# A change to a kernel

A Trainium2 kernel in raw Bass. Each change is traced through the code before it is run; then its result is given, and at the end why.

## The inputs

From the reference program:

~~~python
D_MODEL = 1024
BATCH = 1
SEQ = 512
DEPTH = 1
N_MIXERS = 2
N_HYENA_LAYERS = (DEPTH + N_MIXERS - 1) // N_MIXERS
N_NA_LAYERS = DEPTH // N_MIXERS
GRID_W = 64
RMS_EPS = 1e-6
HY_SHORT_CONV = 3
HY_EMB_DIM = 33
HY_N_BANDS = (HY_EMB_DIM - 1) // 2
HY_FILTER_WIDTH = 64
HY_FAST_DECAY_PCT = 0.3
HY_SLOW_DECAY_PCT = 1.5
HY_DECAY_TARGET = 1e-2
NA_HEADS = 16
NA_HEAD_DIM = D_MODEL // NA_HEADS
NA_KH = 8
NA_KW = 16
FFN_HIDDEN = -(-8 * D_MODEL // (3 * 256)) * 256
DEPTH_2 = 2
CHUNK = 64
N_MEM = 256
A_GROUPS = 4
A_GROUP_DIM = 128
A_WIDTH = A_GROUPS * A_GROUP_DIM
A_BLOCK = 128
FOX_HEADS = 8
FOX_HEAD_DIM = 64
FOX_WIDTH = FOX_HEADS * FOX_HEAD_DIM
Q_BLOCK = 128
POOL_WINDOWS = (2, 4, 8, 16)
POOL_GROUP_DIM = 128
POOL_WIDTH = len(POOL_WINDOWS) * POOL_GROUP_DIM
CONV_WIDTH = 512
CONV_K = 3
MIX_WIDTH = 1024
EVEN_IN = 2 * A_WIDTH + 3 * FOX_WIDTH + FOX_HEADS
ODD_IN = POOL_WIDTH + 3 * CONV_WIDTH
XA_HEADS = 4
XA_HEAD_DIM = 128
XA_WIDTH = XA_HEADS * XA_HEAD_DIM
def setup_inputs(seed=0):
    out = dict(first_inputs(seed))
    for name, value in second_inputs(seed + 1).items():
        if name != "x":
            out[name + "_2"] = value
    return out
def setup_inputs(seed=0):
    import zlib
    import numpy as np
    out = dict(_drawn_inputs(seed))
    spreads = {}
    factors = {'norm_ffn': 2.74,
     'hy_f_b1': 8.0,
     'hy_f_b2': 8.0,
     'hy_f_b3': 8.0,
     'hy_f_freq': 8.0,
     'g_xa_2': 8.0,
     'g_mem_2': 5.503,
     'xa_gq_2': 8.0,
     'xa_gk_2': 8.0,
     'e_g_qn_2': 6.017,
     'e_g_kn_2': 5.236,
     'o_s_pool_2': 2.932}
    for name, (base, spread) in spreads.items():
        noise = np.random.default_rng([zlib.crc32(name.encode()), seed]).standard_normal(out[name].shape)
        drawn = base * np.exp(spread * noise) if base else spread * noise
        out[name] = __import__('jax').numpy.asarray(drawn.astype(out[name].dtype))
    for name, factor in factors.items():
        out[name] = (out[name] * factor).astype(out[name].dtype)
    return out
~~~

## The kernel

This version passes the check below. Parts that the changes do not touch are left out, as marked.

~~~python
import math
from contextlib import ExitStack, contextmanager
import numpy as np
import concourse.bass as bass
from concourse import mybir
P = 128
T = 512
D = 1024
KT = D // P
TT = T // P
FF = -(-(8 * D) // (3 * 256)) * 256
FT = FF // P
# ... lines 13 to 18 left out
HEADS, HD = 8, 64
XH, XD = 4, 128
CH = 64
MIXED_AT = 58 * 1024
TWO_PI = (6.28125, 1.9340515136718750e-3, 1.2556659146e-6)
PI_BELOW = 3.1415925
NF = 2 * T
HALF = D // 2
# ... lines 27 to 31 left out
def param_columns():
    col, at = {}, 0
# ... lines 34 to 81 left out
def fox_vector_steps():
# ... lines 83 to 89 left out
    for p in range(PAIRS):
        for qt in range(TT):
            if p + 1 < PAIRS:
                scores(p + 1, qt)
            elif waiting:
                order.append(waiting.pop())
# ... lines 96 to 100 left out
class Count:
    def __init__(self, sem, step=1):
        self.sem, self.step, self.n, self.i, self.per = sem, step, 0, None, 0
    def value(self, back=0):
        v = self.step * (self.n - back)
        return v if self.i is None else self.i * (self.step * self.per) + v
    def next(self, k=1):
        self.n += k
        return self.value()
# ... lines 110 to 119 left out
def build(nc, ins, out):
# ... lines 121 to 127 left out
    def at(name, shape, dtype=F32, offset=None):
        size = 4 * int(np.prod(shape[1:]))
        if offset is None:
            offset = base[0]
            base[0] = -(-(offset + size) // 32) * 32
        assert offset + size <= END, name
        return nc.alloc_sbuf_tensor_at(name, list(shape), dtype, offset=offset)
# ... lines 135 to 141 left out
    x_at = base[0]
# ... lines 143 to 160 left out
    def par(name, k=0, rows=P):
        return param[0:rows, COL[name] + k:COL[name] + k + 1]
# ... lines 163 to 170 left out
    put, _ = area()
# ... lines 172 to 187 left out
    s_hi = put("s_hi", [P, TT, HALF], F32R)
    s_lo = put("s_lo", [P, TT, HALF], F32R)
# ... lines 190 to 193 left out
    late_h, _ = area(h3_at)
    odd_part = late_h("odd_part", [P, 2, HALF])
    prod = late_h("prod", [P, 2, HALF])
    g_pm = at("g_pm", [P, 2, 2, 2, HALF], offset=tmp_at)
    padded, _ = area(tmp_at)
    zbuf = [padded(f"zpad{j}", [P, T + 2]) for j in range(2)]
    tap_abs = tmp[3:5]
    net, _ = area(zpad_at)
    window = [net(f"window{j}", [P, HALF]) for j in range(2)]
    tap0 = net("tap0", [P, HALF])
    feat = net("feat", [33, T])
    fw1 = net("fw1", [33, 64])
    fw2 = net("fw2", [64, 64])
    fw3 = net("fw3", [64, 64])
# ... lines 208 to 213 stand in the diff
        y_lo_at = start + 8 * 4 * HALF
        y_hi.append(at(f"y_hi{half}", [P, 8, HALF], F32R, offset=start))
        y_lo.append(at(f"y_lo{half}", [P, 8, HALF], F32R, offset=y_lo_at))
        y_raw.append(at(f"y_raw{half}", [P, 8, HALF], offset=y_lo_at))
    put, _ = area()
# ... lines 219 to 223 left out
    late, _ = area()
# ... lines 225 to 231 left out
    late, _ = area(v_at)
    q_raw = late("q_raw", [P, TT, T])
# ... lines 234 to 241 left out
    late, _ = area(pos[0] + 8192)
# ... lines 243 to 245 left out
    late, _ = area(pos[0] + 16384 + 8192)
    k_raw = late("k_raw", [P, TT, T])
    ye_hi = put("ye_hi", [P, KT, T], F32R)
    ye_lo = put("ye_lo", [P, KT, T], F32R)
    late, _ = area(tmp_at)
# ... lines 251 to 255 left out
    late, _ = area(a_at)
# ... lines 257 to 284 left out
    late_x, _ = area(mem_at)
    xo_hi = late_x("xo_hi", [P, XH, T], F32R)
    xo_lo = late_x("xo_lo", [P, XH, T], F32R)
    put, _ = area()
# ... lines 289 to 293 left out
    put, _ = area(region + MIXED_AT)
# ... lines 295 to 297 left out
    acc = ctx.enter_context(nc.psum_tensor("acc", [P, 4, 512], F32))
    aux = ctx.enter_context(nc.psum_tensor("aux", [P, 4, 512], F32))
    def sem(name):
        return ctx.enter_context(nc.semaphore(name))
    raw_ready = [sem(f"raw_ready{s}") for s in range(2)]
    raw_clear = sem("raw_clear")
    w_hi_ready = sem("w_hi_ready")
    w_lo_ready = sem("w_lo_ready")
    w_passed = sem("w_passed")
    acc_ready = sem("acc_ready")
    acc_free = sem("acc_free")
    aux_ready = sem("aux_ready")
    aux_free = sem("aux_free")
    act_input = sem("act_input")
# ... lines 312 to 318 stand in the diff
    y_hi_ready = sem("y_hi_ready")
    y_lo_ready = sem("y_lo_ready")
    pool_step = sem("pool_step")
    sq_ready = sem("sq_ready")
# ... lines 323 to 325 left out
    in_x = [sem(f"in_x{j}") for j in range(4)]
    in_ident, in_const, in_filter = sem("in_ident"), sem("in_const"), sem("in_filter")
    in_gain, in_param = sem("in_gain"), sem("in_param")
    in_half = [sem(f"in_half{h}") for h in range(2)]
# ... lines 330 to 336 stand in the diff
    FOX_BLOCK = 18 + FT + 12 + 11 + 2
    CROSS_BLOCKS = [FOX_BLOCK + 2, FOX_BLOCK + 2 + 8 + FT + 12 + 8 + 4]
    n_blocks = [0]
    block_outs = []
    mark, acc_mark = {}, {}
# ... lines 342 to 368 left out
    def _(pe):
        lo_seen, acc_freed, aux_freed = Count(w_lo_ready), Count(acc_free), Count(aux_free)
        inputs, squares, scaled = Count(pe_input), Count(sq_ready), Count(probs_scaled)
        n_acc, n_aux, scores = [0], [0], [0]
        def block_done(outs):
            block_outs.append(outs + scores[0] if outs else 0)
            if outs:
                scores[0] = 0
        def open_acc(name=None):
            acc_mark[name] = n_acc[0]
            if n_acc[0] >= 4:
                pe.wait_ge(acc_free, acc_freed.next())
            n_acc[0] += 1
            return acc[:, (n_acc[0] - 1) % 4, :]
        def open_aux(name=None):
            if n_aux[0] >= 4:
                pe.wait_ge(aux_free, aux_freed.next())
            mark[name] = n_aux[0]
            n_aux[0] += 1
            return aux[:, (n_aux[0] - 1) % 4, :]
        def aux_result(name):
            pe.wait_ge(aux_free, mark[name] + 1)
# ... lines 391 to 402 left out
        def acc_result(name):
            pe.wait_ge(acc_free, acc_mark[name] + 1)
        def wide_block(r_hi, r_lo, kt=KT, outs=2, between=None, wait_from=KT, n=T, rows=P, name=None,
                       inside=None, each=None):
            wh, wl = block_in(kt, rows * outs, whole=kt * rows * outs <= HALF_BLK)
            for o in range(outs):
# ... lines 409 to 421 left out
                last.then_inc(acc_ready, 1)
# ... lines 423 to 425 left out
        def token_blocks(l_hi, l_lo, tiles, name=None, between=None, inside=None):
            banks = []
            for b in range(2):
                wh, wl = block_in(4, 512)
                for t in range(tiles):
# ... lines 431 to 434 left out
                    for k in range(4):
                        if t == 0 and k == 2:
                            second_half()
                        ts = slice(t * P, (t + 1) * P)
                        last = exact(banks[t], l_hi[:, 4 * b + k, ts], l_lo[:, 4 * b + k, ts], wh[:, k, :], wl[:, k, :],
                                     b == 0 and k == 0, b == 1 and k == 3)
                    if b == 1:
                        last.then_inc(acc_ready, 1)
# ... lines 443 to 447 left out
        def stats(sums=sumsq, wait=True):
            if wait:
                pe.wait_ge(acc_free, n_acc[0] - 2)
            bank = open_aux("stats")
            nc.tensor.matmul(bank, ones[:, :], sums[:, :], start=True, stop=True).then_inc(aux_ready, 1)
        def stats_columns(*sums):
            bank = open_aux("stats_columns")
            for j, s in enumerate(sums):
                for t in range(TT):
# ... lines 457 to 468 stand in the diff
        def out_projection(r_hi, r_lo, ready=0, after_first=None):
            for j in range(4):
                wide_block(r_hi, r_lo, wait_from=ready if j == 0 else KT)
# ... lines 472 to 497 left out
        def taps(half, n):
# ... lines 499 to 502 left out
            for r in range(2):
# ... lines 504 to 507 left out
                nc.tensor.matmul(bank, h3[:, n * P:(n + 1) * P], f_wout[:, r, :], start=True, stop=True)\
                    .then_inc(aux_ready, 3 if last_taps and r else 1)
# ... lines 510 to 519 left out
        def signal(half):
            for t in range(TT):
                par, j = t // 2, t % 2
                transposes(("s", half, t), [s_t[:, 4 * half + ct, 256 * j:256 * (j + 1)]
                                            .rearrange("c (n two) -> c two n", two=2)[:, par, :] for ct in range(4)])
        def tap_norms():
# ... lines 526 to 533 left out
            last.then_inc(aux_ready, 4)
        def forward(what, half, f, in_acc):
            for par in range(2):
                for trig in range(2):
                    name = (what, half, f, 2 * par + trig)
# ... lines 539 to 545 stand in the diff
                        last = exact(bank, fwd_hi[:, n, cs], fwd_lo[:, n, cs], r_hi[:, n, :], r_lo[:, n, :],
                                     n == 2 * par, n == 2 * par + 1)
                    last.then_inc(acc_ready if in_acc else aux_ready, 1)
        def inverse(half, in_acc):
            banks = [open_acc(("y", half, ct)) if in_acc else open_aux(("y", half, ct)) for ct in range(4)]
            for j in range(2):
                pe.wait_ge(y_lo_ready, 2 * (2 * half + j + 1))
                for ct in range(4):
                    cs = slice(ct * P, (ct + 1) * P)
                    for odd in range(2):
                        ns = slice(256 * odd, 256 * (odd + 1))
                        for t in (j, 2 + j):
                            last = exact(banks[ct][:, ns], y_hi[half][:, 4 * odd + t, cs], y_lo[half][:, 4 * odd + t, cs],
                                         inv_hi[:, t, ns], inv_lo[:, t, ns], t == 0 and not odd, t == 3 and odd == 1)
                    if j == 1:
                        last.then_inc(acc_ready if in_acc else aux_ready, 1)
        pe.wait_ge(acc_free, 12)
        signal(0)
        fwd_hi, fwd_lo = block_in(TT, 512, whole=True)
        pe.wait_ge(eo_ready, 2 * TT)
        forward("G", 0, 0, True)
        tap_norms()
# ... lines 568 to 589 stand in the diff
            pe.wait_ge(acc_free, first + k + 1)
            transposes(("out", k), [x[:, k, t * P:(t + 1) * P] for t in range(TT)])
        def swiglu(last=False):
            wide_block(a_hi, a_lo, inside=stats, wait_from=0)
# ... lines 594 to 599 left out
            h_in, first = [0], n_acc[0]
            for pair in range(4):
                banks = []
                for k0, k1 in DOWN:
                    wh, wl = block_in(k1 - k0, 256)
                    for o in range(2):
# ... lines 606 to 618 left out
                        if k1 == FT:
                            mm.then_inc(acc_ready, 1)
# ... lines 621 to 629 left out
        def even_sums():
            pe.wait_ge(acc_free, n_acc[0] - 2)
            stats_columns(sumsq, tmp[4])
        def even_roots():
            operand()
            for first in (40, 44):
# ... lines 636 to 639 left out
                last.then_inc(aux_ready, 1)
        def gmlp(g):
# ... lines 642 to 645 left out
            last.then_inc(aux_ready, 1)
        def gmlps():
            operand()
            pe.wait_ge(g_scaled, TT)
            for g in range(4):
                gmlp(g)
        wide_block(a_hi, a_lo, inside=even_sums, wait_from=0)
# ... lines 653 to 655 left out
        token_blocks(a_hi, a_lo, TT, name="g")
        wh, wl = block_in(KT, 8, whole=True)
        bank = open_acc("f")
        open_acc("f spare")
        for k in range(KT):
            last = exact(bank[0:8, :], wh[:, k, :], wl[:, k, :], a_hi[:, k, :], a_lo[:, k, :], k == 0, k == KT - 1)
        last.then_inc(acc_ready, 2)
# ... lines 663 to 669 stand in the diff
        token_blocks(a_hi, a_lo, TT, name="v", between=lambda: head_transposes("k", k_raw))
        operand()
        aux_result(("k", PAIRS - 1))
        assert n_acc[0] % 2 == 0
        def mixed_values(p):
# ... lines 675 to 688 left out
            last.then_inc(aux_ready, 1)
        for what, p, qt in FOX_PE:
            n = P * (qt + 1)
            if what == "S":
# ... lines 693 to 695 left out
                for l, r in ((q_hi, k_hi), (q_hi, k_lo), (q_lo, k_hi)):
                    for j in range(2):
                        rows = slice(HD * j, HD * (j + 1))
                        nc.tensor.matmul(banks[j][:, 0:n], l[rows, p, qt * P:(qt + 1) * P], r[rows, p, 0:n],
                                         start=l is q_hi and r is k_hi, stop=False)
                for j in range(2):
                    h, rows = 2 * p + j, slice(HD * j, HD * j + 40)
                    nc.tensor.matmul(banks[j][:, 0:n], sel_r[rows, h:h + 1].to_broadcast([40, P]), decay_r[rows, 0:n],
                                     start=False, stop=False)
                for j in range(2):
                    nc.tensor.matmul(banks[j][:, n - 2 * P:n], ident_r[:, :], mask_r if qt else mask_0,
                                     start=False, stop=True)                        .then_inc(acc_ready, 1)
            elif what == "T":
                pe.wait_ge(probs_scaled, scaled.next(2))
# ... lines 710 to 718 left out
        banks = [open_acc(("mixed", o)) for o in range(2)]
# ... lines 720 to 730 left out
        for o in range(2):
            cs, k = slice(o * P, (o + 1) * P), KT - 1
            exact(banks[o], wh[:, k, cs], wl[:, k, cs], ye_hi[:, k, :], ye_lo[:, k, :], False, True).then_inc(acc_ready, 1)
        block_done(2)
        memory_transposes(0)
        for _ in range(3):
            wide_block(ye_hi, ye_lo)
        def cross(layer):
# ... lines 739 to 742 left out
            def query_columns(first):
# ... lines 744 to 753 left out
                last.then_inc(aux_ready, 1)
            def scores_of(h):
                acc_result((("query", layer, h // 2), h % 2))
                for j in range(2):
# ... lines 758 to 763 left out
                    last.then_inc(acc_ready, 1)
            def turn(h):
                pe.wait_ge(probs_scaled, scaled.next())
# ... lines 767 to 769 left out
            def mix(h):
# ... lines 771 to 778 left out
                last.then_inc(aux_ready, 1)
# ... lines 780 to 816 left out
        wide_block(a_hi, a_lo, inside=stats, wait_from=0)
# ... lines 818 to 831 left out
        swiglu(last=True)
    @block.vector
    def _(dve):
        V = nc.vector
        acc_done, acc_read = Count(acc_ready), Count(acc_free)
        aux_done, aux_read = Count(aux_ready), Count(aux_free)
        to_act, from_act, to_pe, steps = Count(act_input), Count(act_result), Count(pe_input), Count(dve_step)
        n_acc, n_aux = [0], [0]
# ... lines 840 to 845 left out
        def signal_with(ins, counter):
# ... lines 847 to 849 left out
        def step(ins):
            signal_with(ins, steps)
            settle()
        def for_act(ins):
            signal_with(ins, to_act)
# ... lines 855 to 858 left out
        def take_acc():
            settle()
            dve.wait_ge(acc_ready, acc_done.next())
            n_acc[0] += 1
            return acc[:, (n_acc[0] - 1) % 4, :]
        def free_acc(ins, again=False):
            signal_with(ins, acc_read)
            if again:
                settle()
        def take_aux():
            settle()
            dve.wait_ge(aux_ready, aux_done.next())
            n_aux[0] += 1
            return aux[:, (n_aux[0] - 1) % 4, :]
        def free_aux(ins, again=False):
            signal_with(ins, aux_read)
            if again:
                settle()
        def inverse_root(dst, src, n, scratch, psum, eps):
            half, t = scratch
            first = V.tensor_scalar(half, src, 0.5 / n, 0.5 * eps, ALU.mult, ALU.add)
# ... lines 880 to 897 left out
        def halve(hi, lo, src, last=for_pe):
# ... lines 899 to 910 left out
        def add_square(k, sums, square, last=None):
# ... lines 912 to 916 left out
        def residual(next_gain, after_second=None):
            add = lambda k, bank: V.tensor_tensor(x[:, k, :], x[:, k, :], bank, ALU.add)
            normed_sum(add, next_gain, after_second)
        def normed_sum(add, next_gain, after_second=None):
# ... lines 921 to 935 left out
        for k in range(KT):
            bank, gain = take_aux(), par("norm_mix", k)
            acted()
            for_pe(V.scalar_tensor_tensor(a_lo[:, k, :], bank, gain, a_hi[:, k, :].bitcast(F32), ALU.mult, ALU.subtract))
# ... lines 940 to 954 stand in the diff
        conv_bias = small[:, 104:128]
        step(V.tensor_tensor(conv_bias, conv_weight(0), conv_weight(1), ALU.add))
        step(V.tensor_tensor(conv_bias, conv_bias, conv_weight(2), ALU.add))
        step(V.tensor_tensor(conv_bias, conv_bias, param[:, COL["hy_b_in"]:COL["hy_b_in"] + 24], ALU.mult))
# ... lines 959 to 975 left out
        def taps(half, n):
# ... lines 977 to 982 left out
            if half:
                dve.wait_ge(eo_ready, 2 * (n + 1))
# ... lines 985 to 991 left out
        for b in range(12):
            j, part = b // 3, b % 3
# ... lines 994 to 1001 left out
        def take_four(in_acc):
            settle()
            done, count = (acc_done, n_acc) if in_acc else (aux_done, n_aux)
            dve.wait_ge(done.sem, done.next(4))
# ... lines 1006 to 1008 left out
        def free_four(ins, in_acc):
            freed = acc_read if in_acc else aux_read
            ins.then_inc(freed.sem, 4)
            freed.next(4)
            newest[0] = freed
# ... lines 1014 to 1020 stand in the diff
            V.tensor_tensor(g_pm[:, f, 1, :, :], banks[:, 0:2, :], odd_part[:, :, :], ALU.subtract)
            free_four(V.tensor_tensor(g_pm[:, f, 0, :, :], banks[:, 0:2, :], odd_part[:, :, :], ALU.add), in_acc)
        def both(bank):
            return bank.to_broadcast([P, 2, HALF])
        def signal_sums(in_acc, last=for_act):
            banks = take_four(in_acc)
            acted()
# ... lines 1028 to 1037 stand in the diff
                step(V.tensor_tensor(banks[:, b:b + 2, :], both(banks[:, b + 1:b + 2, :]), g, ALU.mult))
# ... lines 1039 to 1044 stand in the diff
            free_four(V.tensor_tensor(raw[:, 6 + f, :], banks[:, 0, :], prod[:, 1, :], ALU.subtract), in_acc)
        def by_parity(ap):
            return ap.rearrange("p (n two) -> p two n", two=2)
        def gated(half, ct, in_acc):
            k = 4 * half + ct
            bank = (take_acc() if in_acc else take_aux()).rearrange("p (two n) -> p two n", two=2)
            step(V.scalar_tensor_tensor(bank, bank, small[:, 32 + k:33 + k], by_parity(s_t[:, k, :]), ALU.mult, ALU.add))
            (free_acc if in_acc else free_aux)(V.tensor_tensor(by_parity(s_t[:, k, :]), bank, by_parity(x0[:, k, :]), ALU.mult))
# ... lines 1053 to 1055 left out
            halve(c_hi[:, k, :], c_lo[:, k, :], s_t[:, k, :])
        signal(0)
        norms = take_four(False)[:, 3, 0:8]
        free_four(V.reciprocal(small[:, 32:40], norms), False)
# ... lines 1060 to 1084 stand in the diff
                   lambda k: ("norm_ffn", k))
        def hidden_pair(first):
            for j in range(2):
                free_acc(V.tensor_tensor(tmp[j][:, :], take_acc(), rstd[:, :], ALU.mult))
# ... lines 1089 to 1124 left out
        for j, ins in enumerate(newton(small[:, 40:48], small[:, 60:68], small[:, 68:76])):
# ... lines 1126 to 1146 left out
        dve.wait_ge(acc_free, acc_read.value())
# ... lines 1148 to 1150 left out
        ins = V.tensor_tensor(gate[:, :], f_bank[0:8, :], rstd[0:8, :], ALU.mult)
        ins.then_inc(acc_free, 2)
# ... lines 1153 to 1166 left out
        def spatial_gate(g):
            bank = take_aux()
            step(V.scalar_tensor_tensor(bank.rearrange("p (n t) -> p n t", n=TT), bank.rearrange("p (n t) -> p n t", n=TT),
                                        par("e_g_v_2", g), bs_bc[:, g:g + 1, :].to_broadcast([P, TT, P]), ALU.mult, ALU.add))
            free_aux(V.tensor_tensor(u_t[:, g, :], bank, u_t[:, g, :], ALU.mult), again=True)
        def spatial_low(g):
            acted()
# ... lines 1174 to 1185 stand in the diff
            by_time = row_sums[:, cs].rearrange("p (t h) -> p t h", h=HEADS)
            step(V.scalar_tensor_tensor(by_time, by_time, 1.0 / HD,
# ... lines 1188 to 1196 stand in the diff
                acted()
                free_aux(V.scalar_tensor_tensor(lo[:, i, :], bank, gain, hi[:, i, :].bitcast(F32), ALU.mult, ALU.subtract))
        step(V.tensor_scalar(small[:, 1:2], par("e_g_qn_2"), HD ** -0.5, None, ALU.mult))
        spatial_gate(0)
# ... lines 1201 to 1223 left out
        def next_aux():
            dve.wait_ge(aux_ready, aux_done.next())
# ... lines 1226 to 1228 left out
        for what, p, qt in FOX_DVE + [("O", PAIRS - 1, 0)]:
            n = P * (qt + 1)
            if what == "S":
                dve.wait_ge(acc_ready, acc_done.next(2))
# ... lines 1233 to 1237 left out
            elif what == "R":
                dve.wait_ge(acc_free, exp_done[p, qt])
# ... lines 1240 to 1265 left out
        def cross(layer):
# ... lines 1267 to 1277 left out
            for m in range(2):
                scale = small[:, 32 + 4 * m:36 + 4 * m].rearrange("p (h one) -> p h one", one=1).to_broadcast([P, XH, P])
# ... lines 1280 to 1313 left out
            def inverse(h):
                dve.wait_ge(acc_free, exp_done[h])
                i = 4 * (h % 3)
                signal_with(V.reciprocal(small[:, 76 + i:80 + i], small[:, 8 + i:12 + i]), inverted)
# ... lines 1318 to 1420 left out
    def _(act):
        S = nc.scalar
        evac, results, steps, inputs = Count(acc_free), Count(act_result), Count(act_step), Count(act_input)
        outs_done, passed = Count(acc_ready), Count(w_passed)
        raw = [Count(r, 16) for r in raw_ready]
        n_split = [0]
        def split_next():
            b = n_split[0]
            if b >= len(block_outs):
                return
            act.wait_ge(raw_ready[b % 2], raw[b % 2].next())
            if b >= 2:
                outs = block_outs[b - 2]
                if outs:
                    act.wait_ge(acc_ready, outs_done.next(outs))
                else:
                    act.wait_ge(w_passed, passed.next())
            for half in BLK_HALVES:
                S.activation(w_hi[b % 2][:, half], w_raw[b % 2][:, half], ACT.Copy).then_inc(w_hi_ready, 1)
            n_split[0] += 1
        def result(ins):
            ins.then_inc(act_result, 1)
        def step(ins):
            ins.then_inc(act_step, 1)
            act.wait_ge(act_step, steps.next())
        def given(k=1):
            act.wait_ge(act_input, inputs.next(k))
        def evacuated(k=1):
            act.wait_ge(acc_free, evac.next(k))
# ... lines 1450 to 1457 left out
        def residual(gain, blocks=4, per=2, after_second=None):
            for b in range(blocks):
                for k in range(per * b, per * (b + 1)):
                    new_x(k, par(*gain(k)))
                    if k == per * (b + 1) - 1:
                        split_next()
                    if k == 1 and after_second:
                        after_second()
# ... lines 1466 to 1472 stand in the diff
                split_next()
            n = mark[("x", k)]
            act.wait_ge(aux_ready, n + 1)
            if k >= 2:
                act.wait_ge(aux_free, n - 1)
            S.activation(tmp[k % 2][:, :], aux[:, n % 4, :], ACT.Square)
            if k == 0:
                act.wait_ge(aux_free, n)
# ... lines 1481 to 1490 left out
        def even_odd_hi(n):
            S.activation(e_hi[:, n, :], eo[:, 0, n, :], ACT.Copy)
            S.activation(o_hi[:, n, :], eo[:, 1, n, :], ACT.Copy).then_inc(eo_hi_ready, 1)
        def tap_halves(half, n):
            last = mark[("taps", half, n, 1)]
            act.wait_ge(eo_formed, TT * half + n + 1)
# ... lines 1497 to 1499 left out
            S.activation(tap_abs[1][:, :], aux[:, last % 4, :], ACT.Abs)                .then_inc(aux_free, 4 if (half, n) == (1, TT - 1) else 2)
            if half == 0:
                even_odd_hi(n)
            if (half, n) == (0, TT - 1):
                half_inputs(act, 1)
        for b in range(12):
# ... lines 1506 to 1512 stand in the diff
                        tap_halves(*TAPS_AFTER[b - 1])
                row = part * KT + 2 * j + e
                act.wait_ge(z_ready, 2 * b + e + 1)
# ... lines 1516 to 1521 stand in the diff
            if name in acc_mark:
                act.wait_ge(acc_ready, acc_mark[name] + 1)
                return acc
            act.wait_ge(aux_ready, mark[name] + 1)
            return aux
        def freed(name):
            if name in acc_mark:
                act.wait_ge(acc_free, acc_mark[name] + 1)
            else:
# ... lines 1531 to 1543 stand in the diff
                if odd:
                    freed(("S", half, f, 3))
                ts = slice(4 * odd + f, 4 * odd + 4, 2)
                S.activation(y_hi[half][:, ts, :], y_raw[half][:, ts, :], ACT.Copy).then_inc(y_hi_ready, 1)
# ... lines 1548 to 1552 left out
        odd_copy("G", 0, 0)
        freed(("G", 0, 0, 3))
        odd_copy("G", 0, 1)
        for n in range(TT):
# ... lines 1557 to 1589 stand in the diff
                if j:
                    split_next()
                evacuated()
                result(S.activation(tmp[j][:, :], tmp[j][:, :], ACT.Silu))
# ... lines 1594 to 1627 left out
        for i, scale in ((0, 0.0), (1, 1.0), (2, 0.0)):
# ... lines 1629 to 1632 left out
        for t in range(TT):
# ... lines 1634 to 1636 left out
            act.wait_ge(acc_ready, n + 1)
            S.activation(g_tok[:, t, :], acc[:, n % 4, :], ACT.Gelu_apprx_tanh, scale=small[:, 40 + t:41 + t]).then_inc(acc_free, 1)
            act.wait_ge(acc_free, n + 1)
# ... lines 1640 to 1642 left out
        for t in range(TT):
# ... lines 1644 to 1646 left out
            ins_.then_inc(g_scaled, 1)
        split_next()
        given()
        evac.next(2)
        step(S.activation(tmp[4][0:8, :], gate[:, :], ACT.Abs))
        step(S.activation(gate_log[:, :], tmp[4][0:8, :], ACT.Exp, scale=-1.0))
        result(S.activation(gate_log[:, :], gate_log[:, :], ACT.Ln, bias=1.0))
# ... lines 1654 to 1664 stand in the diff
                act.wait_ge(aux_ready, n + 1)
                result(S.activation(hi[:, i, :], aux[:, n % 4, :], ACT.Copy, scale=gain))
# ... lines 1667 to 1680 stand in the diff
        split_next()
        for t in range(TT):
            n = acc_mark[("v", t)]
            act.wait_ge(acc_ready, n + 1)
            for j in range(2):
                ins_ = S.activation(one_of_pair(v_hi, t, j), by_pair(acc[:, n % 4, :])[:, :, j, :], ACT.Copy,
                                    scale=small[:, 40 + t:41 + t])
# ... lines 1688 to 1690 left out
        for what, p, qt in FOX_PE + [("O", PAIRS - 1, 0)]:
            n = P * (qt + 1)
            if what == "S":
                given()
                for j in range(2):
# ... lines 1696 to 1698 left out
                    S.activation(prob_e[j][qt][:, :], bank, ACT.Exp, bias=small[:, 8 + i:9 + i],
                                 accum_out=small[:, 16 + i:17 + i]).then_inc(acc_free, 1)
            elif what == "T":
                for j in range(1 if qt < 2 else 2):
                    m = mark[("T", p, qt, j)]
                    act.wait_ge(aux_ready, m + 1)
                    result(S.activation(turned(pt_hi, p, qt, j), from_bank(aux[:, m % 4, :], qt), ACT.Copy))
            else:
                m = mark[("O", p)]
                act.wait_ge(aux_ready, m + 1)
# ... lines 1709 to 1711 left out
        def memory(layer):
# ... lines 1713 to 1717 left out
            for j in range(4):
                n = mark[("mem", layer, j)]
                act.wait_ge(aux_ready, n + 1)
                for e in range(2):
                    k = 2 * j + e
                    ins_ = S.activation(m_hi[:, k, :], aux[:, n % 4, e * M:(e + 1) * M], ACT.Copy,
                                        scale=par("g_mem_2", 8 * layer + k))
# ... lines 1725 to 1727 left out
        def cross(layer):
            def acc_bank(name):
                n = acc_mark[name]
                act.wait_ge(acc_ready, n + 1)
                return acc[:, n % 4, :]
            def aux_bank(name):
                n = mark[name]
                act.wait_ge(aux_ready, n + 1)
# ... lines 1736 to 1740 left out
            def exponentials(h):
                for j in range(2):
# ... lines 1743 to 1745 left out
                    for e in range(2):
                        c, s = 4 * h + 2 * j + e, 8 + 4 * (h % 3) + 2 * j + e
                        ins_ = S.activation(xp[h % 3][:, 2 * j + e, :], bank[:, e * M:(e + 1) * M], ACT.Exp,
                                            scale=small[:, 96 + c:97 + c], bias=small[:, 88 + 2 * i + e:89 + 2 * i + e],
                                            accum_out=small[:, s:s + 1])
                    ins_.then_inc(acc_free, 1)
# ... lines 1752 to 1764 left out
            for m in range(2):
                bank = aux_bank(("key", layer, m))
                result(S.activation(xk_hi[:, :, m * P:(m + 1) * P], bank.rearrange("p (h c) -> p h c", h=XH), ACT.Copy,
                                    scale=small[:, 1:2]))
# ... lines 1769 to 1795 left out
        for j in range(2):
# ... lines 1797 to 1799 left out
            if j == 0:
                for g in range(4):
                    n = mark[("pool", g)]
                    act.wait_ge(aux_ready, n + 1)
# ... lines 1804 to 1816 left out
    def _(pool):
# ... lines 1818 to 1820 left out
        def lo_half(s):
            for half in BLK_HALVES:
                pool.wait_ge(w_hi_ready, hi_seen.next())
                nc.gpsimd.tensor_tensor(w_lo[s][:, half], w_raw[s][:, half], w_hi[s][:, half].bitcast(F32), ALU.subtract)\
                    .then_inc(w_lo_ready, 1)
        def add_taps(half, n):
            pool.wait_ge(aux_free, mark[("taps", half, n, 1)] + 1)
# ... lines 1828 to 1834 left out
        def even_odd_lo(n):
            pool.wait_ge(eo_hi_ready, eo_seen.next())
            for hi, lo, j in ((e_hi, e_lo, 0), (o_hi, o_lo, 1)):
                nc.gpsimd.tensor_tensor(lo[:, n, :], eo[:, j, n, :], hi[:, n, :].bitcast(F32), ALU.subtract)\
                    .then_inc(eo_ready, 1)
        steps, eo_seen = Count(pool_step), Count(eo_hi_ready)
# ... lines 1841 to 1865 stand in the diff
                lo_half(1)
                first += 1
            if end - first > 1:
# ... lines 1869 to 1887 left out
        first = FOX_BLOCK
        for block in CROSS_BLOCKS:
# ... lines 1890 to 1896 left out
            first = block + 7
        lo_blocks(first, len(block_outs))
    @block.sync
    def _(sp):
# ... lines 1901 to 1910 left out
        def rows(w):
# ... lines 1912 to 1975 left out
        for k in range(KT):
            sp.wait_ge(aux_free, mark[("out", k)] + 1)
# ... lines 1978 to 1981 left out
def kernel(**inputs):
# ... lines 1983 to 1987 left out
    arrays, ins = {}, {}
    given = {n: _np.ascontiguousarray(a) for n, a in inputs.items() if not n.startswith("na_")}
    for name, a in {**given, **shape_constants()}.items():
        arrays[f"in_{name}"] = a
        ins[name] = nc.dram_tensor(f"in_{name}", a.shape, _mybir.dt.from_np(a.dtype), kind="ExternalInput").ap()
# ... lines 1993 to 1996 left out
~~~

## The check

Each version is built for the chip and then run in the instruction-level simulator with its race detector on. The run must end, and the outputs must be finite and agree with the reference within bounds. A version can fail by a data race, a semaphore race, a deadlock, NaN or inf, wrong values, a read of memory that it has not written, or a refusal by the build. The simulator fills memory that was never written with NaN and refuses most reads of bytes that still belong to an earlier tile.

## Change 1, to the kernel above

~~~diff
--- before.py
+++ after.py
@@ -208,6 +208,8 @@
     hbuf = net("hbuf", [64, T])
     kbuf = net("kbuf", [64, T])
     eo = at("eo", [P, 2, TT, HALF], offset=x_at)
+    s_hi = [s_hi, at("s_hi1", [P, TT, HALF], F32R, offset=x_at)]
+    s_lo = [s_lo, at("s_lo1", [P, TT, HALF], F32R, offset=x_at + 4 * TT * HALF)]
     x_again = at("x_again", [P, TT, D], offset=zpad_at)
     y_hi, y_lo, y_raw = [], [], []
     for half, start in enumerate((a_at, eo_at)):
@@ -312,7 +314,7 @@
     act_result = sem("act_result")
     act_step = sem("act_step")
     sine_ready = sem("sine_ready")
-    z_ready, eo_formed = sem("z_ready"), sem("eo_formed")
+    z_ready, eo_formed, g_summed = sem("z_ready"), sem("eo_formed"), sem("g_summed")
     tap_sum = sem("tap_sum")
     eo_hi_ready = sem("eo_hi_ready")
     eo_ready = sem("eo_ready")
@@ -330,7 +332,7 @@
     in_even, in_pool = sem("in_even"), sem("in_pool")
     in_x_again = sem("in_x_again")
     in_mem = [sem(f"in_mem{n}") for n in range(2)]
-    g_scaled = sem("g_scaled")
+    g_scaled, raw_scaled = sem("g_scaled"), sem("raw_scaled")
     sums_inverted, probs_scaled = sem("sums_inverted"), sem("probs_scaled")
     DOWN = [(0, 8), (8, 15), (15, 22)]
     assert DOWN[-1][1] == FT
@@ -457,12 +459,12 @@
                     last = nc.tensor.matmul(bank[:, TT * j + t:TT * j + t + 1], s[:, t * P:(t + 1) * P], ones[:, 0:1],
                                             start=True, stop=True)
             last.then_inc(aux_ready, 1)
-        def transposes(name, parts):
-            bank = open_aux(name)
+        def transposes(name, parts, in_acc=False):
+            bank = open_acc(name) if in_acc else open_aux(name)
             for j, part in enumerate(parts):
                 n = part.shape[0]
                 last = nc.tensor.transpose(bank[:, j * P:j * P + n], part, ident[0:n, 0:n])
-            last.then_inc(aux_ready, 1)
+            last.then_inc(acc_ready if in_acc else aux_ready, 1)
         def plain(name, l, r, rows=P, n=T):
             bank = open_aux(name)
             nc.tensor.matmul(bank[0:rows, 0:n], l, r, start=True, stop=True).then_inc(aux_ready, 1)
@@ -539,7 +541,7 @@
                     if what == "G":
                         r_hi, r_lo = ((e_hi, e_lo), (o_hi, o_lo))[trig]
                     else:
-                        r_hi, r_lo = s_hi, s_lo
+                        r_hi, r_lo = s_hi[half], s_lo[half]
                     bank = open_acc(name) if in_acc else open_aux(name)
                     cs = slice(256 * trig + P * f, 256 * trig + P * (f + 1))
                     for n in (2 * par, 2 * par + 1):
@@ -568,22 +570,23 @@
         forward("G", 0, 1, False)
         aux_result(("s", 0, TT - 1))
         forward("S", 0, 0, True)
+        pe.wait_ge(acc_free, 24)
+        signal(1)
         forward("S", 0, 1, False)
         pe.wait_ge(eo_ready, 4 * TT)
         forward("G", 1, 0, True)
-        signal(1)
-        forward("G", 1, 1, True)
         aux_result(("s", 1, TT - 1))
-        forward("S", 1, 0, False)
-        forward("S", 1, 1, True)
-        block_done(20)
+        forward("S", 1, 0, True)
+        forward("G", 1, 1, False)
+        forward("S", 1, 1, False)
+        block_done(16 + 1)
         pe.wait_ge(in_x_again, 16)
         for k in range(KT):
-            transposes(("x again", k), [x_again[:, t, k * P:(k + 1) * P] for t in range(TT)])
+            transposes(("x again", k), [x_again[:, t, k * P:(k + 1) * P] for t in range(TT)], in_acc=True)
         inv_hi, inv_lo = block_in(4, T, whole=True)
-        inverse(0, False)
-        inverse(1, True)
-        block_done(4)
+        inverse(0, True)
+        inverse(1, False)
+        block_done(KT - 1 + 4)
         operand(4)
         out_projection(c_hi, c_lo, ready=4)
         def out_transposes(k, first):
@@ -663,7 +666,7 @@
         block_done(2)
         token_blocks(a_hi, a_lo, TT, name="q", inside=gmlps)
         def head_transposes(name, raw):
-            acc_result((name, TT - 1))
+            pe.wait_ge(raw_scaled, 1 if name == "q" else 2)
             for i in range(PAIRS):
                 transposes((name, i), [raw[:, t, i * P:(i + 1) * P] for t in range(TT)])
         token_blocks(a_hi, a_lo, TT, name="k", between=lambda: head_transposes("q", q_raw))
@@ -940,15 +943,15 @@
             add_square(k, sumsq, tmp[k % 2], last=free_aux)
         free_aux(V.tensor_copy(param[:, :], take_aux()[:, 0:NCOL]), again=True)
         def layer_argument(j):
-            bank = take_aux()
-            free_aux(V.tensor_scalar(hbuf[:, :], bank[0:64, :], par("hy_f_b%d" % (j + 1), rows=64),
-                                     par("hy_f_freq", rows=64), ALU.add, ALU.mult), again=True)
+            h = take_aux()[0:64, :]
+            step(V.tensor_scalar(h, h, par("hy_f_b%d" % (j + 1), rows=64), par("hy_f_freq", rows=64), ALU.add, ALU.mult))
             magic = 1.5 * 2.0 ** 23
-            step(V.tensor_scalar(kbuf[:, :], hbuf[:, :], 1.0 / (2 * math.pi), magic, ALU.mult, ALU.add))
+            step(V.tensor_scalar(kbuf[:, :], h, 1.0 / (2 * math.pi), magic, ALU.mult, ALU.add))
             step(V.tensor_scalar(kbuf[:, :], kbuf[:, :], -magic, None, ALU.add))
             for part in TWO_PI:
-                step(V.scalar_tensor_tensor(hbuf[:, :], kbuf[:, :], -part, hbuf[:, :], ALU.mult, ALU.add))
-            for_act(V.tensor_scalar(hbuf[:, :], hbuf[:, :], PI_BELOW, -PI_BELOW, ALU.min, ALU.max))
+                step(V.scalar_tensor_tensor(h, kbuf[:, :], -part, h, ALU.mult, ALU.add))
+            ins = V.tensor_scalar(hbuf[:, :], h, PI_BELOW, -PI_BELOW, ALU.min, ALU.max)
+            free_aux(ins)
         layer_argument(0)
         def conv_weight(i):
             return param[:, COL["hy_conv_w"] + 24 * i:COL["hy_conv_w"] + 24 * (i + 1)]
@@ -1014,7 +1017,7 @@
         def signal(half):
             banks = take_four(False)
             acted()
-            free_four(V.tensor_tensor(s_lo[:, :, :], banks[:, :, :], s_hi[:, :, :].bitcast(F32), ALU.subtract), False)
+            free_four(V.tensor_tensor(s_lo[half][:, :, :], banks[:, :, :], s_hi[half][:, :, :].bitcast(F32), ALU.subtract), False)
         def filter_sums(f, in_acc):
             banks = take_four(in_acc)
             acted()
@@ -1028,10 +1031,19 @@
             step(V.tensor_tensor(banks[:, 2:4, :], banks[:, 0:2, :], odd_part[:, :, :], ALU.subtract))
             last(V.tensor_tensor(banks[:, 0:2, :], banks[:, 0:2, :], odd_part[:, :, :], ALU.add))
             settle()
-        def products(half, f, in_acc):
+        def sums_elsewhere(in_acc):
+            done, freed, count = (acc_done, acc_read, n_acc) if in_acc else (aux_done, aux_read, n_aux)
+            done.next(4)
+            freed.next(4)
+            count[0] += 4
+        def products(half, f, in_acc, inside=None):
             banks = acc if in_acc else aux
             raw = y_raw[half]
+            if half:
+                dve.wait_ge(g_summed, f + 1)
             for sign in range(2):
+                if sign and inside:
+                    inside()
                 b = 2 * sign
                 g = g_pm[:, f, sign, :, :]
                 step(V.tensor_tensor(prod[:, :, :], both(banks[:, b:b + 1, :]), g, ALU.mult))
@@ -1039,6 +1051,8 @@
                 re, im = (prod[:, 0, :], prod[:, 1, :]) if sign else (banks[:, 1, :], banks[:, 0, :])
                 V.tensor_tensor(re, prod[:, 0, :], banks[:, b + 1, :], ALU.subtract)
                 step(V.tensor_tensor(im, prod[:, 1, :], banks[:, b, :], ALU.add))
+            if (half, f) == (1, 0):
+                dve.wait_ge(aux_ready, mark[("G", 1, 1, 3)] + 1)
             V.tensor_tensor(raw[:, f, :], banks[:, 1, :], prod[:, 0, :], ALU.add)
             for_act(V.tensor_tensor(raw[:, 2 + f, :], banks[:, 0, :], prod[:, 1, :], ALU.add))
             V.tensor_tensor(raw[:, 4 + f, :], banks[:, 1, :], prod[:, 0, :], ALU.subtract)
@@ -1060,25 +1074,24 @@
         filter_sums(0, True)
         filter_sums(1, False)
         signal_sums(True)
-        products(0, 0, True)
+        products(0, 0, True, inside=lambda: signal(1))
         signal_sums(False)
         products(0, 1, False)
-        filter_sums(0, True)
-        signal(1)
-        filter_sums(1, True)
-        signal_sums(False)
-        products(1, 0, False)
-        signal_sums(True, last=step)
-        products(1, 1, True)
-        aux_done.next(KT)
-        aux_read.next(KT)
-        n_aux[0] += KT
-        gated(0, 0, False)
+        sums_elsewhere(True)
+        signal_sums(True)
+        products(1, 0, True)
+        sums_elsewhere(False)
+        signal_sums(False, last=step)
+        products(1, 1, False)
+        acc_done.next(KT)
+        acc_read.next(KT)
+        n_acc[0] += KT
+        gated(0, 0, True)
         for ct in range(1, 4):
-            gated(0, ct, False)
+            gated(0, ct, True)
             gated_low(0, ct - 1)
         for ct in range(4):
-            gated(1, ct, True)
+            gated(1, ct, False)
             gated_low(*((1, ct - 1) if ct else (0, 3)))
         gated_low(1, 3)
         normed_sum(lambda k, bank: V.scalar_tensor_tensor(x[:, k, :], bank, par("hy_b_out", k), x[:, k, :], ALU.add, ALU.add),
@@ -1174,12 +1187,11 @@
             halve(ye_hi[:, g, :], ye_lo[:, g, :], u_t[:, g, :], last=step)
         def by_head(ap):
             return ap.rearrange("p (h d) -> p h d", h=HEADS)
+        scaled = Count(raw_scaled)
         def normalized_heads(raw, first, end):
             scr = [row_small[:, 32 * i:32 * (i + 1)] for i in range(4)]
             row_sums, mult, half, square = scr
-            banks = []
             for t in range(first, end):
-                banks.append(take_acc())
                 acted()
                 step(V.tensor_reduce(row_sums[:, 8 * t:8 * t + 8], by_head(tmp[t][:, :]), axis=AX.X, op=ALU.add))
             cs = slice(8 * first, 8 * end)
@@ -1188,9 +1200,13 @@
                                         eps_of[:, first:end].rearrange("p (t one) -> p t one", one=1)
                                         .to_broadcast([P, end - first, HEADS]), ALU.mult, ALU.add))
             root(mult[:, cs], row_sums[:, cs], 1, (half[:, cs], square[:, cs]), psum=False, eps=0.0)
-            for t, bank in zip(range(first, end), banks):
+            n_acc[0] += end - first
+            acc_done.next(end - first)
+            dve.wait_ge(acc_free, acc_read.next(end - first))
+            for t in range(first, end):
                 scale = mult[:, 8 * t:8 * t + 8].rearrange("p (h one) -> p h one", one=1).to_broadcast([P, HEADS, HD])
-                free_acc(V.tensor_tensor(by_head(raw[:, t, :]), by_head(bank), scale, ALU.mult))
+                ins = V.tensor_tensor(by_head(raw[:, t, :]), by_head(raw[:, t, :]), scale, ALU.mult)
+            (signal_with if end == TT else lambda ins, _: step(ins))(ins, scaled)
         def heads_low(hi, lo, gain):
             for i in range(PAIRS):
                 bank = take_aux()
@@ -1466,7 +1482,7 @@
         act.dma_start(ca[:, 0:P], ins["const_a"][:, 0:P]).then_inc(in_ident, 16)
         act.dma_start(row_a[0:8, :], ins["norm_mix"].rearrange("a (r c) -> (a r) c", c=P)).then_inc(in_gain, 16)
         def sine(j):
-            given()
+            act.wait_ge(aux_free, mark[("layer", j)] + 1)
             S.activation(h3[:, :] if j == 2 else hbuf[:, :], hbuf[:, :], ACT.Sin).then_inc(sine_ready, 1)
         for k in range(KT):
             if k == 2:
@@ -1506,7 +1522,6 @@
             j, part = b // 3, b % 3
             for e in range(2):
                 if e:
-                    split_next()
                     if b in (1, 2):
                         sine(b)
                     if b - 1 in TAPS_AFTER:
@@ -1516,6 +1531,7 @@
                 evac.next()
                 result(S.activation(acc[:, (2 * b + e) % 4, :], zbuf[e][:, 0:T], ACT.Identity,
                                     bias=small[:, 104 + row:105 + row], scale=par("hy_conv_w", row)))
+            split_next()
             if b in TAPS_AFTER:
                 windows(*TAPS_AFTER[b])
         def banks_of(name):
@@ -1531,13 +1547,20 @@
                 act.wait_ge(aux_free, mark[name] + 1)
         def signal(half):
             banks = banks_of(("s", half, TT - 1))
-            result(S.activation(s_hi[:, :, :], banks[:, :, :], ACT.Copy))
+            if half:
+                act.wait_ge(eo_ready, 4 * TT)
+            result(S.activation(s_hi[half][:, :, :], banks[:, :, :], ACT.Copy))
             for ct in range(4):
                 k = 4 * half + ct
                 S.activation(s_t[:, k, :], s_t[:, k, :], ACT.Copy, scale=par("hy_skip", k))
         def odd_copy(what, half, f):
             banks = banks_of((what, half, f, 3))
             result(S.activation(odd_part[:, :, :], banks[:, 2:4, :], ACT.Copy))
+        def filter_copy(f, in_acc):
+            given()
+            banks = banks_of(("G", 1, f, 3))
+            S.activation(g_pm[:, f, 0, :, :], banks[:, 0:2, :], ACT.Copy)
+            S.activation(odd_part[:, :, :], banks[:, 2:4, :], ACT.Copy).then_inc(acc_free if in_acc else aux_free, 4)
         def spectrum_high(half, f):
             given()
             for odd in range(2):
@@ -1557,33 +1580,31 @@
             even_odd_hi(n)
         freed(("G", 0, 1, 3))
         odd_copy("S", 0, 0)
+        signal(1)
         given()
         odd_copy("S", 0, 1)
+        act.dma_start(x_again[:, :, :], ins["x"][0].rearrange("(t p) d -> p t d", p=P)).then_inc(in_x_again, 16)
         spectrum_high(0, 0)
-        given()
-        odd_copy("G", 1, 0)
+        filter_copy(0, True)
+        act.wait_ge(g_summed, 1)
+        odd_copy("S", 1, 0)
         spectrum_high(0, 1)
-        signal(1)
-        freed(("G", 1, 0, 3))
-        odd_copy("G", 1, 1)
-        freed(("G", 1, 1, 3))
-        odd_copy("S", 1, 0)
-        given()
+        filter_copy(1, False)
+        act.wait_ge(g_summed, 2)
         odd_copy("S", 1, 1)
-        act.dma_start(x_again[:, :, :], ins["x"][0].rearrange("(t p) d -> p t d", p=P)).then_inc(in_x_again, 16)
+        for k in range(KT):
+            n = acc_mark[("x again", k)]
+            act.wait_ge(acc_ready, n + 1)
+            S.activation(x[:, k, :], acc[:, n % 4, :], ACT.Copy).then_inc(acc_free, 1)
+        spectrum_high(1, 0)
         split_next()
-        spectrum_high(1, 0)
-        for k in range(KT):
-            n = mark[("x again", k)]
-            act.wait_ge(aux_ready, n + 1)
-            S.activation(x[:, k, :], aux[:, n % 4, :], ACT.Copy).then_inc(aux_free, 1)
         spectrum_high(1, 1)
         for half in range(2):
             for ct in range(4):
                 if (half, ct) == (1, 3):
                     split_next()
                 gated_high(half, ct)
-        evac.next(24)
+        evac.next(16 + KT + 4)
         residual(lambda k: ("norm_ffn", k))
         def hidden_pair(first):
             for j in range(2):
@@ -1654,11 +1675,13 @@
         def spatial_high(g):
             act.wait_ge(aux_free, mark[("gmlp", g)] + 1)
             result(S.activation(ye_hi[:, g, :], u_t[:, g, :], ACT.Copy))
-        def raw_squares(name, first, end):
+        def raw_squares(name, raw, first, end):
             for t in range(first, end):
                 n = acc_mark[(name, t)]
                 act.wait_ge(acc_ready, n + 1)
                 result(S.activation(tmp[t][:, :], acc[:, n % 4, :], ACT.Square))
+                act.wait_ge(acc_free, n)
+                S.activation(raw[:, t, :], acc[:, n % 4, :], ACT.Copy).then_inc(acc_free, 1)
         def heads_high(name, hi, gain):
             for i in range(PAIRS):
                 n = mark[(name, i)]
@@ -1667,14 +1690,14 @@
         spatial_high(0)
         spatial_high(1)
         split_next()
-        raw_squares("q", 0, 2)
+        raw_squares("q", q_raw, 0, 2)
         spatial_high(2)
-        raw_squares("q", 2, 4)
+        raw_squares("q", q_raw, 2, 4)
         split_next()
         spatial_high(3)
         heads_high("q", q_hi, small[:, 1:2])
         split_next()
-        raw_squares("k", 0, 4)
+        raw_squares("k", k_raw, 0, 4)
         evac.next(2 * TT)
         split_next()
         heads_high("k", k_hi, par("e_g_kn_2"))
@@ -1841,25 +1864,33 @@
         lo_half(0)
         lo_half(1)
         for b in range(12):
-            lo_half(b % 2)
             if b - 1 in TAPS_AFTER:
                 half, n = TAPS_AFTER[b - 1]
                 add_taps(half, n)
                 if half == 0:
                     even_odd_lo(n)
-        def spectrum_low(half):
-            for f in range(2):
-                for odd in range(2):
-                    ts = slice(4 * odd + f, 4 * odd + 4, 2)
-                    pool.wait_ge(y_hi_ready, y_seen.next())
-                    nc.gpsimd.tensor_tensor(y_lo[half][:, ts, :], y_raw[half][:, ts, :], y_hi[half][:, ts, :].bitcast(F32),
-                                            ALU.subtract).then_inc(y_lo_ready, 1)
+            lo_half(b % 2)
+        def spectrum_low(half, f):
+            for odd in range(2):
+                ts = slice(4 * odd + f, 4 * odd + 4, 2)
+                pool.wait_ge(y_hi_ready, y_seen.next())
+                nc.gpsimd.tensor_tensor(y_lo[half][:, ts, :], y_raw[half][:, ts, :], y_hi[half][:, ts, :].bitcast(F32),
+                                        ALU.subtract).then_inc(y_lo_ready, 1)
+        def filter_sums(f, freed, marks):
+            pool.wait_ge(freed, marks[("G", 1, f, 3)] + 1)
+            nc.gpsimd.tensor_tensor(g_pm[:, f, 1, :, :], g_pm[:, f, 0, :, :], odd_part[:, :, :], ALU.subtract)
+            nc.gpsimd.tensor_tensor(g_pm[:, f, 0, :, :], g_pm[:, f, 0, :, :], odd_part[:, :, :], ALU.add)\
+                .then_inc(g_summed, 1)
         y_seen = Count(y_hi_ready)
         for n in range(TT):
             even_odd_lo(n)
-        spectrum_low(0)
+        spectrum_low(0, 0)
+        filter_sums(0, acc_free, acc_mark)
+        spectrum_low(0, 1)
+        filter_sums(1, aux_free, mark)
+        spectrum_low(1, 0)
         lo_half(0)
-        spectrum_low(1)
+        spectrum_low(1, 1)
         lo_half(1)
         def lo_blocks(first, end):
             if first % 2:
~~~

### Trace

1. Hunks in order.
 - `s_hi`/`s_lo` become pairs; the second pair lies at `x_at`, over `eo` and `x`.
 - New semaphores `g_summed` and `raw_scaled`.
 - `transposes` may use an `acc` bank. `forward` picks `s_hi[half]`.
 - PE order becomes S00, signal(1), S01, G10, S10, G11, S11. "x again" and `inverse(0)` go to acc, `inverse(1)` to aux; `block_done(16 + 1)`, then `block_done(KT - 1 + 4)`.
 - `head_transposes` waits on `raw_scaled`.
 - DVE: `layer_argument` works in PSUM; `products` gets `inside`, a `g_summed` wait and a wait for G11; `sums_elsewhere` advances counters; `normalized_heads` scales `raw` in place.
 - ACT: `sine` waits on `aux_free`; conv splits move to the end of a trip; `filter_copy`, an earlier `x_again` DMA, and `raw_squares` that also evacuates.
 - Pool: `add_taps` goes before `lo_half`, `spectrum_low` runs per f, and `filter_sums` is new.

2. Does the second signal pair fit? Each half is 4*512*4 = 8192 bytes; the pair covers `x_at`..+16384, exactly `eo` (2*4*512*4). Who still reads `eo`? ACT `even_odd_hi` and Pool `even_odd_lo`. ACT waits `eo_ready` 4*TT = 16, which is two increments for each of eight Pool calls. DVE writes `s_lo[1]` after `acted()`, so it follows the same wait. `x` is rewritten by ACT only after `acc_ready >= acc_mark[("x again", k)] + 1`. Those transposes follow S11 on PE, and the Trainium skill's TensorE page says matmuls complete in program order. Closed.

3. Acc numbering: the conv uses 0..23, G00 24..27, S00 28..31, G10 32..35, S10 36..39, "x again" 40..47, `inverse(0)` 48..51. DVE follows: filter sums, S00/products, `sums_elsewhere(True)` for G10, S10/products, then KT, then `gated(0, ...)` at bank 48 % 4 = 0. ACT `evac.next(16 + KT + 4)` = 28 gives 52. Aux order: s0, norms, G01, s1, S01, G11, S11, `inverse(1)`. DVE takes s1 inside `products(0,0)`, then S01, skips G11, and takes S11 and y1. The counts agree.

4. Do `given` and `for_act` pair? DVE sends S00, p00, S01, p01, S10, p10, p11 (S11 uses `last=step`). ACT consumes given, `spectrum_high(0,0)`, `filter_copy(0)`, `spectrum_high(0,1)`, `filter_copy(1)`, `spectrum_high(1,0)`, `spectrum_high(1,1)`: seven, in the same order. `filter_copy(0)` overwrites `odd_part` after S01's sums have read it, and `g_pm[:, 0]` after p00. Pool reads after `acc_free` reaches 36; ACT waits `g_summed` 1 before the next `odd_copy`. f = 1 is the same with aux and `g_summed` 2. Pool operands are all SBUF, so they are legal.

5. Can the new order deadlock? `products(0,0)` needs ACT `signal(1)`, which needs PE `signal(1)`. That needs only G01's aux banks and `acc_free` 24. G10 then opens on S00's banks after p00. G11 opens on S01's aux banks after p01; p10 waits for G11, which PE issues before S11. S11 needs `filter_copy(1)`, whose given comes from S10's sums, earlier than p10. No cycle. That G11 wait also protects the e/o operands from the `raw` writes at `eo_at`.

6. `layer_argument`: three sines each lose a `given` and three `for_act` go, so the counts stay paired. Each step on the bank settles before the next. The last write of `hbuf` carries the `aux_free` increment, and `sine` waits for it. The lines opening ("layer", j) are left out. In the conv loop the split of block b+2 waits for block b's two outputs, already produced. Pool handles taps first, and ACT does its tap work before the split, so the two orders match.

7. `raw_squares`: ACT copies to `raw` after `acc_free >= n`; DVE waits for all those frees, scales in place, and increments `raw_scaled` at t = 3, giving 1 for q and 2 for k. PE waits on these values. What last used the bytes of `q_raw` is in lines left out.

8. Weight slots. Pool runs two `lo_half` calls, twelve in the loop, then `lo_half(0)` and `lo_half(1)`. So forward weights are block 12 (slot 0), inverse weights block 13 (slot 1), and the two late splits are blocks 14 and 15. Split 14 waits 24 + 17 = 41 on `acc_ready`, which is the "x again" 0 transpose. It follows S11 on PE, so every reader of slot 0 is finished. That closes block 12.

9. Split 15 rewrites `w_hi[1]`, where `inv_hi` lies. `outs = block_outs[b - 2]` is KT - 1 + 4 = 11, so `act.wait_ge(acc_ready, outs_done.next(outs))` waits for 52. Value 52 is the last increment of `inverse(0, True)`. `inverse(1, False)` comes after it and signals `aux_ready`, so this wait says nothing of it. The replaced code had `inverse(1, True)` with `block_done(4)`, so the same wait then covered the last reader.

10. Does another wait close it? The split stands at `if (half, ct) == (1, 3): split_next()`, before `gated_high(1, 3)`. The prior call is `gated_high(1, 2)`, whose body is left out. If it waits for ("y", 1, 2) to be freed, DVE has then seen only the third aux increment. PE's trip j = 1, ct = 3 comes after that: for both `odd` values it reads `inv_hi[:, t, ns]` and `inv_lo[:, t, ns]` for t = 1 and 3, and only then makes the fourth increment. DVE waits for that in `gated(1, 3)`, which the split does not wait for. `raw_ready` speaks of the weight DMA, not of PE's last group. Pool's `lo_half(1)` follows `w_hi_ready` and rewrites `w_lo[1]` under the same gap. No printed line orders PE's last group before these writes.

11. Weighing. Banks, counters and overlays of the reordered spectrum stage agree. The fault found is the reuse of weight slot 1 while `inverse(1)`'s fourth output may still be reading it. PE may well be ahead in time, in which case the values would come out right, but nothing printed orders the two accesses, and the race detector is on. The left-out body of `gated_high` is the remaining doubt. The forecast is a data race on `w_hi[1]`/`w_lo[1]`.

Verdict before the run: it fails with a data race (chance of passing: 23 in 100).

### Result

The version failed with a data race.

~~~text
RaceCondition: Single-core race (core 0)
WRITE(w_hi1_57) without proper synchronization with prior op READ(w_hi1_57) which is PE instruction #1078, but this WRITE is only synchronized with PE instructions through #1075.
Prior Instruction I-1433 :  PE Matmult out=[dt.float32@aux_set+1536:[[2048, 128], [1, 256]]] in=[dt.float32r@w_hi1_57_set+512:[[2048, 128], [1, 256]], dt.float32r@y_lo1_109_set+896:[[4096, 128], [1, 128]]] start_tensor_calc=False stop_tensor_calc=False tile_size=(128, 128) tile_position=(0, 0) 
Current Instruction I-10285 : ACT Activation wait:S[acc_ready]>=52 out=[dt.float32r@w_hi1_57_set:[[2048, 128], [1, 1024]]] in=[dt.float32@w_raw1_55_set:[[2048, 128], [1, 1024]], 0, 1, 0] func=ActivationFunctionType.Copy  update:S[w_hi_ready]++1
~~~

## Trying a fix

Steps 9 and 10 found it: I-10285 waits only for `acc_ready` 52, while PE #1078 writes `aux` bank 3 of `inverse(1, False)` and reads `w_hi1` at 512, t = 1. The split needs the fourth `aux_ready` increment, which one ACT wait there supplies.

~~~diff
--- before.py
+++ after.py
@@ -1603,4 +1603,5 @@
             for ct in range(4):
                 if (half, ct) == (1, 3):
+                    act.wait_ge(aux_ready, mark[("y", 1, 3)] + 1)
                     split_next()
                 gated_high(half, ct)
~~~

The increment for ("y", 1, 3) sits on PE's last reader of slot 1, so ACT's write follows it, and Pool's `lo_half(1)` follows through `w_hi_ready`. No cycle arises: `inverse(1)` needs `spectrum_high(1, 1)` and `spectrum_low(1, 1)`, both earlier, and its banks are freed by `products(1, 1)`. Counts stay unchanged. The remaining risk is a second race, most likely over bytes of `q_raw` or `k_raw`, whose earlier users are left out. Chance of passing: 80 in 100.

The patched version passed the check.

The run confirms that the added wait removes the race and that no other fault stops the check; the patched version was not run on a chip. It cures the fault and leaves the change whole. It gives up only the overlap of split 15 with the fourth output of `inverse(1, False)`. Putting the split after `gated_high(1, 3)` would likely serve too, but that body is left out.

## Why change 1 failed

A wait permits reuse of a buffer only if the increment it waits for follows the buffer's last reader; a count on another semaphore that an earlier group completes does not. In the kernel before the change, `inverse(1, True)` ended block 13, so the same split waited for 24 + 20 + 4 = 48, its last increment. The Trainium skill's architecture page calls unsynchronised access by two engines a real hazard, so a chip is exposed as well.

The trace in hindsight. The forecast before the first run was right. Steps 8 to 10 decided it, and they hold.

Step 10 rested on the left-out body of `gated_high`; the message settles that doubt, since it shows the fourth output's read left unordered. It names `w_hi1` alone. The `w_lo[1]` half of the finding is not shown by it, though the same gap reaches it through `w_hi_ready`.

The patched version differs only by one wait, so the doubts left in step 6 (the ("layer", j) lines) and step 7 (earlier use of the bytes of `q_raw`), and the forecast's fear of a second race there, brought no failure in the simulator.

To carry over. When work that reads a buffer, such as a matmul group reading its weights, is moved from one ready semaphore to another, recount every wait that uses the old semaphore to permit reuse of that buffer, and check that it, or another wait ahead of the write, still covers the last reader.
